# A change to a kernel

A Trainium2 kernel in raw Bass. Each change is traced through the code before it is run; then its result is given, and at the end why.

## The inputs

From the reference program:

~~~python
D_MODEL = 1024
BATCH = 1
SEQ = 1024
DEPTH = 1
DEC_BATCH = 8
DEC_SEQ = 1
PAST_LEN = 8192
PAGE_SIZE = 128
MIX_WIDTH = D_MODEL
HEAD_DIM = 64
RWKV_WIDTH = MIX_WIDTH // 2
RWKV_HEADS = RWKV_WIDTH // HEAD_DIM
RWKV_DECAY_LORA = 64
RWKV_A_LORA = 64
RWKV_GATE_LORA = 128
RWKV_GN_EPS = 64e-5
SWA_WIDTH = MIX_WIDTH - RWKV_WIDTH
SWA_HEADS = SWA_WIDTH // HEAD_DIM
SWA_KV_HEADS = 2
SWA_GROUP = SWA_HEADS // SWA_KV_HEADS
WINDOW = 128
ROPE_THETA = 10000.0
ATTN_SCALE = HEAD_DIM ** -0.5
D_FF = 2816
CONV_WIDTH = 3
NORM_EPS = 1e-6
MASK_VALUE = -1e30
RWKV_SIZES = (RWKV_WIDTH, RWKV_WIDTH, RWKV_WIDTH, RWKV_DECAY_LORA, RWKV_A_LORA, RWKV_GATE_LORA)
RWKV_COLS = sum(RWKV_SIZES)
SWA_SIZES = (SWA_WIDTH, SWA_KV_HEADS * HEAD_DIM, SWA_KV_HEADS * HEAD_DIM)
PROJ_COLS = RWKV_COLS + sum(SWA_SIZES)
kernel_name = 'hymba_rwkv7_swa_sink_convffn_step'
~~~

The reference program's inputs, by name, type and shape:

~~~text
x_prompt: float32 [1, 1024, 1024]
x_sample: float32 [8, 1, 1024]
state_rwkv_wkv: float32 [1, 8, 8, 64, 64]
state_rwkv_shift: float32 [1, 8, 1792]
cache_swa_k: float32 [1, 8, 128, 2, 64]
cache_swa_v: float32 [1, 8, 128, 2, 64]
state_ffn_conv: float32 [1, 8, 2, 5632]
c_prompt: float32 [1, 1024]
c_sample: float32 [8, 1024]
w_ada: float32 [1, 1024, 6144]
b_ada: float32 [1, 6144]
norm_pre_mix: float32 [1, 1024]
norm_post_mix: float32 [1, 1024]
norm_pre_ffn: float32 [1, 1024]
norm_post_ffn: float32 [1, 1024]
w_in: float32 [1, 1024, 2560]
rwkv_mu: float32 [1, 1792]
rwkv_w0: float32 [1, 512]
rwkv_w_up: float32 [1, 64, 512]
rwkv_a0: float32 [1, 512]
rwkv_a_up: float32 [1, 64, 512]
rwkv_g_up: float32 [1, 128, 512]
rwkv_k_k: float32 [1, 512]
rwkv_k_a: float32 [1, 512]
rwkv_r_k: float32 [1, 8, 64]
rwkv_ln_w: float32 [1, 512]
rwkv_ln_b: float32 [1, 512]
swa_sinks: float32 [1, 8]
w_out: float32 [1, 1024, 1024]
ffn_w_up: float32 [1, 1024, 5632]
ffn_conv_w: float32 [1, 3, 5632]
ffn_conv_b: float32 [1, 5632]
ffn_w_down: float32 [1, 2816, 1024]
~~~

## The kernel

This version passes the check below. Parts that the changes do not touch are left out, as marked.

~~~python
from contextlib import ExitStack
import numpy as np
import concourse.bass as bass
from concourse import mybir
F32 = mybir.dt.float32
F32R = mybir.dt.float32r
U32 = mybir.dt.uint32
BF16 = mybir.dt.bfloat16
ALU = mybir.AluOpType
ACT = mybir.ActivationFunctionType
AX = mybir.AxisListType
P = 128
D = 1024
KD = D // P
T = 1024
NS = 8
N = T + NS
# ... lines 18 to 26 left out
C = 64
# ... lines 28 to 30 left out
PO = 2
# ... lines 32 to 37 left out
BLK = 16
# ... lines 39 to 47 left out
def columns(table):
    at, n = {}, 0
    for name, width in table:
        at[name] = (n, n + width)
# ... lines 52 to 55 left out
def build_program(nc, io):
    ctx = ExitStack()
    with ctx:
# ... lines 59 to 82 left out
        (PT,), REM = place([("PT", [P, PC, PW], F32)], PT0)
# ... lines 84 to 88 left out
        (S4, PR, VA, Kf, Vf, KTs, kvrow, sS, sP, sPT, mx, nm, sk, den, rd), at = place([
            ("S4", [P, 4, 4, 2 * P], F32), ("PR", [P, 2, 4, 2, P], F32),
            ("VA", [P, NT, P], F32), ("Kf", [P, NS, P], F32), ("Vf", [P, NS, P], F32), ("KTs", [P, NS, P], F32),
            ("kvrow", [NS, 2, P], F32), ("sS", [P, 64], F32), ("sP", [64, P], F32), ("sPT", [P, 64], F32),
            ("mx", [P, 4, 4], F32), ("nm", [P, 4, 4], F32), ("sk", [P, 4, 4], F32), ("den", [P, 4, 4], F32),
            ("rd", [P, 4, 4], F32)], REM)
# ... lines 95 to 97 left out
        (VJ, EB, VI, BN, KN, vTm, LT, MkT, DA, dtmp), at = place([
            ("VJ", [P, 2, NCH, C], F32), ("EB", [P, N + 64], F32), ("VI", [P, 2, NCH, C], F32), ("BN", [P, 2, NCH, C], F32),
            ("KN", [P, 2, NCH, C], F32), ("vTm", [P, NCH, C], F32), ("LT", [P, NCH, C], F32), ("MkT", [P, NCH, C], F32),
            ("DA", [P, BLK, BLK], F32), ("dtmp", [P, 64], F32)], REM)
        assert at <= RING - 3 * 4 * T
        (UNI, KB, Dm, DT, MP), at = place([
            ("UNI", [P, 7, NCH, C], F32), ("KB", [P, NCH, C], F32), ("Dm", [P, NCH, C], F32), ("DT", [P, NCH, C], F32),
            ("MP", [P, NCH, C], F32)], RING - 3 * 4 * T)
        Aff, R, Alpha = (UNI[:, 0], UNI[:, 4]), (UNI[:, 1], UNI[:, 3]), UNI[:, 2]
        AFF_R, READS = (UNI[:, 0:2], UNI[:, 3:5]), (UNI[:, 1:3], UNI[:, 2:4])
        ST, ET = UNI[:, 5], UNI[:, 6]
        VJ, VI, BN, KN, vTm, LT, MkT, KB, Dm, DT, MP = (x[:] for x in (VJ, VI, BN, KN, vTm, LT, MkT, KB, Dm, DT, MP))
        bT, NbT = (BN[:, 0], BN[:, 1]), (BN[:, 1], BN[:, 0])
        kTm, NkT = (KN[:, 0], KN[:, 1]), (KN[:, 1], KN[:, 0])
        Bx, Beta = EB[:, 0:N], EB[:, 0:T].rearrange("p (u c) -> p u c", c=C)
# ... lines 113 to 115 left out
        (TE, DW, SMP), at = place([("TE", [P, BLK, 32], F32), ("DW", [P, BLK, BLK], F32),
            ("SMP", [P, NJ, 6, NS], F32)], FB)
        keep = nc.alloc_sbuf_tensor_at("keep", [P, T], BF16, offset=base + at)
        (V6, V32, Osm, sa), at = place([
            ("V6", [P, 6, HD], F32), ("V32", [P, 32], F32), ("Osm", [P, 32], F32), ("sa", [P, 32], F32)], at)
# ... lines 121 to 143 left out
        ps = ctx.enter_context(nc.psum_tensor("ps", [P, 8, 512], F32))
# ... lines 145 to 147 left out
        def param(name, n):
            return par[:, PARAM_AT[name][0] + n:PARAM_AT[name][0] + n + 1]
        def params(name):
            return par[:, PARAM_AT[name][0]:PARAM_AT[name][1]]
# ... lines 152 to 155 left out
        def col(first, n):
            return par[:, bass.ds(n + first, 1)]
# ... lines 158 to 163 left out
        ones, ident, bones = const("ones"), const("ident"), const("headsum")
# ... lines 165 to 170 left out
        sq_used = sem("sq_used")
        h_ready, h_hi, h_lo = sem("h_ready"), sem("h_hi"), sem("h_lo")
        w_hi, w_lo = sem("w_hi"), sem("w_lo")
        proj_ready, proj_out = sem("proj_ready"), sem("proj_out")
# ... lines 175 to 188 stand in the diff
            if j < 0:
                return [("decay", 0), ("sample", 0), ("rate", 0), ("sample", 1), ("norm", 0), ("sample", 2), ("kf", 0),
                        ("rkk", 0), ("sample", 3), ("kk", 0), ("bonus", 0), ("sample", 4), ("scan", 0), ("exps", 0),
# ... lines 192 to 204 stand in the diff
            of_chain = ("chain", "outer")
            if j == NJ:
                return [x for x in pieces if x[0] in of_chain]
            if j == 0:
                pieces = [x for x in pieces if x[0] not in of_chain]
            if j == NJ - 1:
                out, n = [], 0
                for x in pieces:
                    if x == ("chain", 7):
                        out.append(("turn_sample", 0))
                    if x[0] in PREP:
                        if x[0] not in ("decay", "rate", "scan", "bonus", "norm"):
# ... lines 217 to 221 left out
                pieces = out
            return pieces
        def half_count(j, half):
            return 2 * j + half + 1
        SIGNALS = {
            "unit_mm": {"values": ["p_values"], "p1a": ["p1a_mm"], "p1b": ["p1b_mm"], "p0": ["p0_mm"], "p2a": ["p2a_mm"],
                        "p2b": ["p2b_mm"], "W1": ["W1_mm"], "X": ["X_mm"], "J1": ["J1_mm"], "J2": ["J2_mm"], "J3": ["J3_mm"],
                        "Q": ["Q_mm"], "EO": ["EO_mm"], "AR": ["AR_mm"]},
            "unit_act": {"values": ["v_tokens"], "low": ["diag_out"], "p1b": ["bt_out"], "p0": ["at_out"], "p2b": ["kt_out"],
                         "W1": ["w1_out"], "spread": ["d_ready", "dt_ready"], "X": ["x_out"], "Q": ["q_out"],
                         "EO": ["e_out", "o_part"]},
            "unit_dve": {"low": ["md_out", "low_out"], "nbt": ["nbt_out"], "mnk": ["mkt_out", "nkt_out"],
                         "spread": ["d_turned", "dt_turned"], "J1": ["j1_out"], "J2": ["j2_out"], "J3": ["j3_out"],
# ... lines 235 to 249 left out
        def signal(name):
            return s(HOME[name])
        def nth(name, count):
            return s(HOME[name]), COUNTS[name][count - 1]
# ... lines 254 to 261 left out
        def _(sp):
            def dma(dst, src, signal):
                return nc.sync.dma_start(dst, src).then_inc(signal, 16)
# ... lines 265 to 381 left out
        def _(pe):
# ... lines 383 to 460 left out
            def values(i):
# ... lines 462 to 490 left out
            def sample_attention(n):
                if n == 0:
                    pe.wait_ge(s("cache_in"), 32)
                    pe.wait_ge(s("masked"), 2 * NT)
                    for b in range(NS):
                        mm = nc.tensor.transpose(ps[:, b // 4, (b % 4) * P:(b % 4 + 1) * P], Kf[:, b, :], ident)
                    mm.then_inc(s("sk_turns"), 1)
                elif n == 1:
                    pe.wait_ge(s("sk_turned"), 1)
                    for b in range(NS):
                        for kv in range(2):
                            h = slice(HD * kv, HD * kv + HD)
                            mm = nc.tensor.matmul(ps[:, 2 + kv, b * 4:b * 4 + 4], KTs[h, b, :],
                                                  PT[h, 14:18, PO + T + b], start=True, stop=True)
                    mm.then_inc(s("s_scored"), 1)
                elif n == 2:
                    pe.wait_ge(s("s_copied"), 1)
                    nc.tensor.transpose(ps[0:64, 0, 0:P], sS[:], ident).then_inc(s("s_turns"), 1)
                elif n == 3:
                    pe.wait_ge(s("s_probs"), 1)
                    nc.tensor.transpose(ps[:, 2, 0:64], sP[:], ident[0:64, 0:64]).then_inc(s("s_turns"), 1)
# ... lines 512 to 517 left out
                                                  start=True, stop=True)
                    mm.then_inc(s("s_valued"), 1)
                    pe.wait_ge(s("s_mixed"), 1)
            def by_head_sum(bank, src):
                for t in range(3):
# ... lines 523 to 541 stand in the diff
                    if j == 0:
                        pe.wait_ge(s("tanh_w"), 1)
                        pe.wait_ge(s("mixed"), NT)
                    else:
                        pe.wait_ge(*nth("v_tokens", j))
                    for t in range(3):
                        mm = nc.tensor.matmul(ps[:, 4 + t, 0:SL], lora[0:64, j * P:(j + 1) * P],
                                              PT[0:64, 12, PO + t * SL:PO + (t + 1) * SL], start=True, stop=True)
                    mm.then_inc(signal("p_decay"), 1)
                elif piece == "rate":
                    pe.wait_ge(*nth("sig_decay", j + 1))
                    for t in range(3):
                        mm = nc.tensor.matmul(ps[:, 4 + t, 0:SL], lora[64:P, j * P:(j + 1) * P],
                                              PT[64:P, 12, PO + t * SL:PO + (t + 1) * SL], start=True, stop=True)
                    mm.then_inc(signal("p_rate"), 1)
                elif piece == "norm":
                    pe.wait_ge(*nth("sig_rate", j + 1))
                    pe.wait_ge(*nth("k_square", j + 1))
                    by_head_sum(4, F3).then_inc(signal("p_norm"), 1)
                elif piece == "bonus":
                    pe.wait_ge(*nth("k_floor", j + 1))
                    pe.wait_ge(*nth("rkk", j + 1))
# ... lines 564 to 573 stand in the diff
                elif piece == "turn_sample":
                    pe.wait_ge(*nth("v_tokens", NJ))
                    pe.wait_ge(s("smp_ready"), NJ)
                    pe.wait_ge(*nth("exps", NJ))
                    for x in range(NJ):
                        mm = nc.tensor.transpose(ps[0:48, 6, x * P:(x + 1) * P], SMP[:, x].rearrange("p q b -> p (q b)"),
                                                 ident)
                    mm.then_inc(s("smp_turns"), 1)
                elif piece == "p1a":
                    if first:
                        pe.wait_ge(*nth("alpha", j + 1))
                        pe.wait_ge(*nth("beta", j + 1))
                        pe.wait_ge(*nth("ends_ready", j + 1))
                        if j >= 1:
# ... lines 588 to 650 stand in the diff
                    if j >= 1:
                        pe.wait_ge(s("o_done"), 2 * j)
                elif c == 1:
# ... lines 654 to 660 stand in the diff
                mm.then_inc(s("state_mm"), 1)
            def outer(j, half):
                if half == 0:
                    pe.wait_ge(s("state_ready"), NCH * (j + 1))
                else:
                    pe.wait_ge(s("o_done"), 2 * j + 1)
                for c in range(max(1, 8 * half), 8 * half + 8):
                    for h in HEADS:
                        mm = nc.tensor.matmul(ps[h, 7, c % 8 * C:c % 8 * C + C], ST[h, c - 1], R[j % 2][h, c],
                                              start=True, stop=True)
                mm.then_inc(s("outer_mm"), 1)
            for j in range(-1, NJ + 1):
                for piece, x in order(j):
                    if piece == "sample":
                        sample_attention(x)
                    elif piece == "chain":
                        chain(j - 1, x)
                    elif piece == "outer":
                        outer(j - 1, x)
# ... lines 680 to 682 left out
            for j in range(NJ):
                mm = nc.tensor.transpose(ps[:, 5, j * NS:(j + 1) * NS], OR[:, j * P:(j + 1) * P], ident[0:NS, 0:NS])
# ... lines 685 to 688 left out
            def gn_gate(j, bank):
# ... lines 690 to 693 left out
            def gn_mean(j, bank):
                by_head_sum(bank, PT[:, 8 + j, PO:PW]).then_inc(s("gn_mean"), 1)
            def gn_var(j, bank):
                pe.wait_ge(s("gn_square"), j + 1)
                by_head_sum(bank, XG[j]).then_inc(s("gn_var"), 1)
# ... lines 699 to 798 left out
        def _(act):
            mark = [0]
            def link(ins):
                mark[0] += 1
                ins.then_inc(act_step, 1)
# ... lines 804 to 810 left out
            def ada_out(g, bank):
# ... lines 812 to 814 left out
                nc.scalar.activation(ada_row[:], ps[:, bank, :], ACT.Copy).then_inc(s("ada_row"), 1)
# ... lines 816 to 827 left out
            def whi(slot2, slot4):
                nc.scalar.activation(spl[:, slot2, 0], raw[:, slot4], ACT.Copy).then_inc(w_hi, 1)
# ... lines 830 to 832 left out
            for k in range(KD):
                act.wait_ge(h_ready, k + 1)
                nc.scalar.activation(XS[:, k, 0], xT[:, k], ACT.Copy).then_inc(h_hi, 1)
            def evac(n):
                act.wait_ge(proj_ready, n + 1)
                nc.scalar.activation(slices(PT[:, ORDER[n], PO:PW]), three(n % 2), ACT.Copy).then_inc(proj_out, 1)
            for n in range(PC):
# ... lines 840 to 844 left out
                if n == 10:
                    act.wait_ge(s("shifted"), 1)
                    nc.scalar.activation(PT[0:64, 12, PO:PW], PT[0:64, 12, PO:PW], ACT.Tanh).then_inc(s("tanh_w"), 1)
                    act.wait_ge(s("shifted"), 2)
                    nc.scalar.activation(PT[:, 13, PO:PW], PT[:, 13, PO:PW], ACT.Sigmoid).then_inc(s("sig_g"), 1)
            act.wait_ge(s("shifted"), RC)
            for n in range(2):
                act.wait_ge(s("v_turns"), n + 1)
                nc.scalar.activation(VA[:, 4 * n:4 * n + 4, :], ps[:, 6 + n, :].rearrange("p (i c) -> p i c", c=P),
                                     ACT.Copy).then_inc(s("v_turned"), 1)
            act.wait_ge(s("kvrow_turned"), 1)
            nc.scalar.activation(kvrow[:], ps[0:NS, 6, 0:2 * P].rearrange("p (i c) -> p i c", c=P),
                                 ACT.Copy).then_inc(s("kvrow_ready"), 1)
# ... lines 858 to 865 left out
            def move(u):
# ... lines 867 to 871 left out
                nc.scalar.activation(PR[:, u % 2, :, kt, :],
                                     ps[:, 4:6, :].rearrange("p b (j k c) -> p (b j) k c", k=2, c=P)[:, :, kt, :],
                                     ACT.Copy).then_inc(s("probs_turned"), 1)
            def mixed_out(i):
                act.wait_ge(s("valued"), i + 1)
                nc.scalar.activation(PT[:, 14:18, PO + i * P:PO + (i + 1) * P],
                                     ps[:, 6, :].rearrange("p (j c) -> p j c", c=P),
                                     ACT.Copy).then_inc(s("mixed"), 1)
# ... lines 880 to 890 left out
            def sample_attention(n):
                if n == 0:
                    act.wait_ge(s("sk_turns"), 1)
                    nc.scalar.activation(KTs[:], ps[:, 0:2, :].rearrange("p b (i c) -> p (b i) c", c=P),
                                         ACT.Copy).then_inc(s("sk_turned"), 1)
                elif n == 1:
                    act.wait_ge(s("s_scored"), 1)
                    nc.scalar.activation(sS[:].rearrange("p (b v g) -> p v b g", v=2, g=4),
                                         ps[:, 2:4, 0:32].rearrange("p v (b g) -> p v b g", g=4), ACT.Copy).then_inc(s("s_copied"), 1)
# ... lines 900 to 903 left out
                elif n == 3:
                    act.wait_ge(s("s_turns"), 2)
                    nc.scalar.activation(sPT[:], ps[:, 2, 0:64], ACT.Copy).then_inc(s("s_turned"), 1)
                elif n == 4:
                    act.wait_ge(s("s_valued"), 1)
                    nc.scalar.activation(PT[:, 14:18, PO + T:PW], ps[:, 1, 0:32].rearrange("p (b j) -> p j b", j=4),
                                         ACT.Copy).then_inc(s("s_mixed"), 1)
            def piece_of(piece, j, x):
                half = x // 2 if piece in QUARTERS else x
                par, n = j % 2, half_count(j, half)
                u = slice(8 * half, 8 * half + 8)
                side = const("side")
# ... lines 916 to 921 left out
                elif piece == "rate":
# ... lines 923 to 932 left out
                    nc.scalar.activation(F3, PT[:, 4 + j, PO:PW], ACT.Square, scale=param("rwkv_k_k", j)
# ... lines 934 to 937 left out
                elif piece == "norm":
# ... lines 939 to 942 left out
                elif piece == "exps":
                    act.wait_ge(*nth("scan", j + 1))
# ... lines 945 to 947 left out
                    nc.scalar.activation(R[par].rearrange("p u c -> p (u c)"), F0[:, 0:T], ACT.Exp, scale=-KAPPA)
                    nc.scalar.activation(Bx[:, 0:T], F0[:, 0:T], ACT.Exp, scale=KAPPA)
                    nc.scalar.activation(SMP[:, j, 1, :], F0[:, T:N], ACT.Exp, scale=-KAPPA).then_inc(signal("exps"), 1)
                elif piece == "values":
# ... lines 952 to 959 stand in the diff
                elif piece == "low":
                    act.wait_ge(*nth("p1a_mm", n))
                    nc.scalar.activation(MdA[:, u], two_wide(half)[:, :, 1 - par, 0:32], ACT.Identity, scale=side[:, 0:1]
# ... lines 963 to 979 stand in the diff
                        act.wait_ge(*nth(turned, j + 1))
                        nc.scalar.activation(dst[:, :, 0:32], src, ACT.Identity, scale=side[:, 0:1])
                        nc.scalar.activation(dst[:, :, 32:C], src, ACT.Identity, scale=side[:, 1:2]
# ... lines 983 to 989 stand in the diff
                                         ).then_inc(signal("q_out"), 1)
                elif piece == "EO":
                    act.wait_ge(*nth("EO_mm", n))
                    if j >= 1:
# ... lines 994 to 1001 stand in the diff
                        sample_attention(x)
                    elif piece not in ("chain", "outer", "solve") and tells(piece, x):
                        piece_of(piece, j + 1 if piece in PREP else j, x)
            act.wait_ge(s("or_turns"), 1)
            nc.scalar.activation(PT[:, 8:12, PO + T:PW], ps[:, 5, 0:4 * NS].rearrange("p (j b) -> p j b", b=NS),
                                 ACT.Copy).then_inc(s("o_sample"), 1)
            def gn_square(j):
                act.wait_ge(s("centred"), j + 1)
                nc.scalar.activation(XG[j], PT[:, j, PO:PW], ACT.Square).then_inc(s("gn_square"), 1)
# ... lines 1011 to 1017 left out
            def mix_hi(k, row, signal):
                nc.scalar.activation(XS[:, k, 0], PT[:, row, PO:PW], ACT.Copy).then_inc(s(signal), 1)
# ... lines 1020 to 1046 left out
            for n in range(KD):
# ... lines 1048 to 1053 left out
                nc.scalar.activation(slices(MO[:, n]), three(n % 2), ACT.Copy).then_inc(s("out_out"), 1)
# ... lines 1055 to 1061 left out
            def w3(m_slot, in_count, used):
# ... lines 1063 to 1065 left out
                nc.scalar.activation(spl3[:, m_slot, 0], raw3[:, m_slot], ACT.Copy).then_inc(s("w3_hi"), 1)
# ... lines 1067 to 1070 left out
            for k in range(KD):
                act.wait_ge(s("h2_ready"), k + 1)
                nc.scalar.activation(XS[:, k, 0], MO[:, k], ACT.Copy).then_inc(s("h2_hi"), 1)
# ... lines 1074 to 1081 left out
            def gate_up(pair, slot):
# ... lines 1083 to 1085 left out
                nc.scalar.activation(act2[:, slot, 0], G[:], ACT.Copy).then_inc(s("g_hi"), 1)
# ... lines 1087 to 1122 left out
        def _(pool):
# ... lines 1124 to 1129 left out
            nc.gpsimd.memset(keep[:, 0:T:C], 0.0).then_inc(s("sets"), 1)
            def small_copies(j):
                pool.wait_ge(*nth("kf", j + 1))
                pool.wait_ge(*nth("kk", j + 1))
                for n, src in ((0, F3), (2, F4), (3, F1), (4, PT[:, j, PO:PW]), (5, PT[:, 8 + j, PO:PW])):
                    ins = nc.gpsimd.tensor_copy(SMP[:, j, n, :], src[:, T:N])
                ins.then_inc(s("smp_ready"), 1)
            def whole_decay(j):
# ... lines 1138 to 1140 left out
                nc.gpsimd.tensor_tensor(Aff[j % 2], const("eye").unsqueeze(1).broadcast_to([P, NCH, C]),
                                        R[j % 2][:, :, C - 1:C].broadcast_to([P, NCH, C]), ALU.mult).then_inc(s("aff"), 1)
            def solve(j, part):
# ... lines 1144 to 1165 left out
            def add_squares(src, total, count, added):
                for k in range(KD - 1):
# ... lines 1168 to 1170 left out
                    else:
                        pool.wait_ge(s("sq_added"), added + k)
                        nc.gpsimd.tensor_tensor(total, total, src(k), ALU.add).then_inc(s("sq_added"), 1)
            def scale(dst, src, by):
                for k in range(POOL_FROM, KD):
                    nc.gpsimd.tensor_tensor(dst[:, k, 0:T], src[:, k, 0:T], by[:, 0:T], ALU.mult).then_inc(s("scaled"), 1)
# ... lines 1177 to 1190 left out
        def _(dve):
            mark, past = [0], [0]
            def link(ins):
                mark[0] += 1
                ins.then_inc(dve_step, 1)
# ... lines 1196 to 1202 left out
            for k in range(KD):
# ... lines 1204 to 1206 left out
                else:
                    dve.wait_ge(sq_used, k)
                    nc.vector.tensor_tensor(sqA_sum, sqA_sum, sqA[k % 2], ALU.add).then_inc(sq_used, 1)
# ... lines 1210 to 1220 left out
            for k in range(KD):
                ins = nc.vector.tensor_tensor(xT[:, k], xT[:, k], rs[:], ALU.mult)
# ... lines 1223 to 1231 left out
            def low(k):
# ... lines 1233 to 1238 left out
            for k in range(KD):
                nc.vector.tensor_scalar(xT[:, k, 0:T], xT[:, k, 0:T], gs1[:, k, 0:1], mod[:, k, 0:1],
                                        ALU.mult, ALU.add).then_inc(h_ready, 1)
# ... lines 1242 to 1245 left out
            nc.vector.memset(PT[:, :, 0:PO], 0.0).then_inc(mod_ready, 1)
            dve.wait_ge(mod_ready, 1)
            def rotate(c, n):
# ... lines 1249 to 1252 left out
                nc.vector.tensor_tensor(x, dif[:, 0], dif[:, 1], ALU.add).then_inc(s("rotated"), 1)
            def shift(c):
# ... lines 1255 to 1258 left out
                nc.vector.scalar_tensor_tensor(x, d, param("rwkv_mu", c), x, ALU.mult, ALU.add).then_inc(s("shifted"), 1)
# ... lines 1260 to 1280 left out
            def mask_max(u):
# ... lines 1282 to 1288 left out
                nc.vector.scalar_tensor_tensor(S4[:, v, :, lo:], sc, SCALE, win, ALU.mult, ALU.add).then_inc(s("masked"), 1)
# ... lines 1290 to 1317 left out
            nc.vector.tensor_scalar(sc_mod[:], params("rwkv_k_a"), -1.0, 1.0, ALU.mult, ALU.add).then_inc(s("sc_ready"), 1)
# ... lines 1319 to 1339 left out
            def piece_of(piece, j, x):
                half = x // 2 if piece in QUARTERS else x
                par, n = j % 2, half_count(j, half)
                r, k, v = (PT[:, c + j, PO:PW] for c in (0, 4, 8))
                u = slice(8 * half, 8 * half + 8)
                side, half_of = const("side"), const("half")
                if piece == "scan":
# ... lines 1347 to 1349 left out
                    nc.vector.tensor_tensor_scan(F0[:, 0:T], keep[:], F0[:, 0:T], 0.0, ALU.mult, ALU.add
                                                 ).then_inc(signal("scan"), 1)
                elif piece == "kf":
                    dve.wait_ge(*nth("k_rate", j + 1))
                    nc.vector.tensor_tensor(F4, F4, k, ALU.mult).then_inc(signal("kf"), 1)
                elif piece == "rkk":
                    dve.wait_ge(*nth("kf", j + 1))
                    if j == 0:
                        dve.wait_ge(s("mixed"), NT)
                    else:
                        dve.wait_ge(*nth("p1b_mm", 2 * j))
                    nc.vector.scalar_tensor_tensor(Bx, r, param("rwkv_r_k", j), F4, ALU.mult, ALU.mult
                                                   ).then_inc(signal("rkk"), 1)
# ... lines 1363 to 1370 left out
                elif piece == "alpha":
# ... lines 1372 to 1374 left out
                    nc.vector.scalar_tensor_tensor(Alpha[:, :, 1:C], unit(F3)[:, :, 1:C], -1.0, R[par][:, :, 0:C - 1],
                                                   ALU.mult, ALU.mult)
                    nc.vector.tensor_scalar(Alpha[:, :, 0:1], unit(F3)[:, :, 0:1], -1.0, None, ALU.mult
                                            ).then_inc(signal("alpha"), 1)
# ... lines 1379 to 1385 stand in the diff
                    nc.vector.tensor_tensor(Beta, unit(F1), Beta, ALU.mult).then_inc(signal("beta"), 1)
                elif piece == "ends":
                    dve.wait_ge(*nth("alpha", j + 1))
                    dve.wait_ge(s("aff"), j + 1)
                    nc.vector.tensor_tensor(R[par], unit(r), R[par], ALU.mult).then_inc(signal("ends_ready"), 1)
                elif piece == "low":
# ... lines 1392 to 1394 left out
                    reads = two_wide(half)[:, :, 1 - par]
                    nc.vector.scalar_tensor_tensor(MdA[:, u], reads[:, :, 32:C], side[:, 1:2], MdA[:, u], ALU.mult, ALU.add
                                                   ).then_inc(signal("md_out"), 1)
                    nc.vector.tensor_tensor(LT[:, u], reads, all8(const("beyond")), ALU.mult).then_inc(signal("low_out"), 1)
                elif piece == "nbt":
                    nc.vector.tensor_tensor(NbT[par][:, u], two_wide(half)[:, :, par], all8(const("upto")), ALU.mult
                                            ).then_inc(signal("nbt_out"), 1)
                elif piece == "mnk":
                    dve.wait_ge(*nth("p2a_mm", n))
                    nc.vector.tensor_tensor(MkT[:, u], two_wide(half)[:, :, 1 - par], all8(const("after")), ALU.mult
                                            ).then_inc(signal("mkt_out"), 1)
                    nc.vector.tensor_tensor(NkT[par][:, u], two_wide(half)[:, :, par], all8(const("upto")), ALU.mult
                                            ).then_inc(signal("nkt_out"), 1)
                elif piece == "turn" and x == 0:
# ... lines 1409 to 1411 left out
                elif piece == "turn":
# ... lines 1413 to 1415 left out
                    nc.vector.scalar_tensor_tensor(DA[:], TE[:, :, BLK:2 * BLK], half_of[:, 1:2], DA[:], ALU.mult, ALU.add
# ... lines 1417 to 1421 left out
                elif piece == "spread":
                    done = D_STEPS - 4
                    for md, src, told in ((MdA, DW[:].rearrange("p r x -> p x r"), "d_turned"), (MdB, DW[:], "dt_turned")):
# ... lines 1425 to 1429 left out
                                                    ).then_inc(s("d_step"), 1)
                        done += 2
                        d_wait(j, done)
                        nc.vector.transpose(md.rearrange("p c (z y) -> p y z c", z=2), TE[:].rearrange("p q r -> p (q r)")
# ... lines 1434 to 1445 stand in the diff
                    dve.wait_ge(s("states_out"), 16 * j)
                nc.vector.tensor_copy(ST[:, c], ps[:, 7, 0:C]).then_inc(s("state_ready"), 1)
            def outer(j, half):
                first = C if half == 0 else 0
                dve.wait_ge(s("outer_mm"), half_count(j, half))
                dve.wait_ge(*nth("o_part", half_count(j, half)))
                o = PT[:, 8 + j, PO + 512 * half + first:PO + 512 * half + 512]
                nc.vector.tensor_tensor(o, ps[:, 7, first:512], o, ALU.add).then_inc(s("o_done"), 1)
# ... lines 1454 to 1457 left out
            def sample(n):
# ... lines 1459 to 1461 left out
                elif n == 1:
                    link(nc.vector.tensor_reduce(sa[:], sTmp, AX.X, ALU.add))
# ... lines 1464 to 1471 left out
                elif n == 6:
                    link(nc.vector.tensor_tensor(sWKV, sWKV, sTmp, ALU.add))
                elif n == 7:
                    link(nc.vector.tensor_tensor(sTmp, sWKV, over_v(4), ALU.mult))
                elif n == 8:
                    nc.vector.tensor_reduce(Osm[:], sTmp, AX.X, ALU.add).then_inc(s("sample_o"), 1)
# ... lines 1478 to 1491 left out
            def centre(j):
                dve.wait_ge(s("gn_mean"), j + 1)
                nc.vector.scalar_tensor_tensor(slices(PT[:, j, PO:PW]), three(min(j, 1)), -1.0 / HD,
                                               slices(PT[:, 8 + j, PO:PW]), ALU.mult, ALU.add).then_inc(s("centred"), 1)
# ... lines 1496 to 1543 left out
            for k in range(KD):
# ... lines 1545 to 1548 left out
                nc.vector.scalar_tensor_tensor(X2[:, k, 0:T], MO[:, k, 0:T], gate[:, 0, k, 0:1], X2[:, k, 0:T], ALU.mult,
                                               ALU.add).then_inc(s("x1_ready"), 1)
# ... lines 1551 to 1564 left out
            for k in range(KD):
# ... lines 1566 to 1569 left out
                nc.vector.tensor_scalar(MO[:, k, 0:T], MO[:, k, 0:T], gs2[:, k, 0:1], mod[:, 24 + k, 0:1], ALU.mult,
                                        ALU.add).then_inc(s("h2_ready"), 1)
# ... lines 1572 to 1583 left out
            nc.vector.tensor_tensor(conv_add[:], conv_add[:], cu, ALU.add).then_inc(s("g_done"), 1)
# ... lines 1585 to 1656 left out
            for k in range(KD):
# ... lines 1658 to 1661 left out
                nc.vector.scalar_tensor_tensor(acc[:, k, 0:T], acc[:, k, 0:T], gate[:, 1, k, 0:1], X1[:, k, 0:T], ALU.mult,
                                               ALU.add).then_inc(s("y_ready"), 1)
def _consts():
# ... lines 1665 to 1680 left out
    low = np.arange(BLK)[:, None] > np.arange(BLK)[None, :]
# ... lines 1682 to 1684 left out
    half = HD // 2
# ... lines 1686 to 1765 left out
~~~

## The check

Each version is built for the chip and then run in the instruction-level simulator with its race detector on. The run must end, and the outputs must be finite and agree with the reference within bounds. A version can fail by a data race, a semaphore race, a deadlock, NaN or inf, wrong values, a read of memory that it has not written, or a refusal by the build. The simulator fills memory that was never written with NaN and refuses most reads of bytes that still belong to an earlier tile. The race detector takes semaphore waits and drains, with what follows from them, as order. Queue order serves between TensorE's matmuls and transposes, except in the row-tile case below; on another engine it does not order a compute instruction's write after an earlier compute instruction's read, whatever the distance. It also counts as data races, when nothing orders them, two engines on one PSUM bank and 32-partition quadrant, reads included; two matmuls from different row tiles of one tiling mode into one bank and quadrant; and two Pool instructions in which different Q7 cores both read or both write the same 16 partitions, the cores being counted from each operand's start partition. A wait on an engine's compute instruction covers its earlier compute instructions. Most reads of SBUF or PSUM bytes last written under another tensor's name are refused, padding included.

## Change 1, to the kernel above

~~~diff
--- before.py
+++ after.py
@@ -175,14 +175,20 @@
         S = {}
         def two_wide(half):
             return ps[:, 2 * half:2 * half + 2, :].rearrange("p b (c x s) -> p (b c) x s", x=2, s=C)
-        def one_wide(bank):
-            return ps[:, bank, :].rearrange("p (c s) -> p c s", s=C)
+        def narrow(half, side):
+            return ps[:, 2 * half:2 * half + 2, 256 * side:256 * side + 256].rearrange("p z (u s) -> p z u s", s=C)
+        def by_parity(x):
+            return x.rearrange("p (z u) c -> p z u c", z=2)
+        def place_of(c):
+            return 8 * (c // 8) + 4 * (c % 2) + c % 8 // 2
+        def bank_of(c):
+            return 2 * (c // 8) + c % 2
         HEADS = (slice(0, HD), slice(HD, P))
         SAMPLE_STEPS = 9
         PREP = ("decay", "rate", "norm", "kf", "rkk", "kk", "bonus", "scan", "exps", "alpha", "kappa", "beta",
                 "ends")
         QUARTERS = ("p1a", "p2a", "Q", "EO", "AR")
-        ONCE = ("values", "p2b", "W1")
+        ONCE = ("values",)
         def tells(piece, x):
             return x % 2 == 1 if piece in QUARTERS + ONCE else True
         def order(j):
@@ -192,13 +198,13 @@
                         ("alpha", 0), ("kappa", 0), ("beta", 0), ("ends", 0)]
             def quarters(name):
                 return [(name, x) for x in range(4)]
-            pieces = [("p1a", 0), ("chain", 0), ("p1a", 1), ("chain", 1), ("p1a", 2), ("low", 0), ("chain", 2), ("p1a", 3),
-                      ("chain", 3), ("nbt", 0), ("values", 0), ("chain", 4), ("low", 1), ("values", 1), ("turn", 0),
-                      ("chain", 5), ("p1b", 0), ("turn", 1), ("solve", 0), ("chain", 6), ("p0", 0), ("nbt", 1), ("chain", 7),
-                      ("p1b", 1), ("chain", 8), ("p0", 1), ("decay", 0), ("chain", 9), ("p2a", 0), ("chain", 10),
-                      ("p2a", 1), ("rate", 0), ("chain", 11), ("p2a", 2), ("mnk", 0), ("chain", 12), ("p2a", 3), ("chain", 13),
-                      ("kf", 0), ("norm", 0), ("chain", 14), ("p2b", 0), ("mnk", 1), ("chain", 15), ("p2b", 1), ("outer", 0),
-                      ("W1", 0), ("W1", 1), ("spread", 0), ("outer", 1), ("rkk", 0), ("scan", 0), ("X", 0), ("X", 1),
+            pieces = [("p1a", 0), ("p1a", 1), ("chain", 0), ("p1a", 2), ("low", 0), ("chain", 1), ("p1a", 3), ("chain", 2),
+                      ("nbt", 0), ("values", 0), ("chain", 3), ("low", 1), ("values", 1), ("turn", 0), ("chain", 4), ("p1b", 0),
+                      ("p0", 0), ("chain", 5), ("turn", 1), ("solve", 0), ("nbt", 1), ("chain", 6), ("p1b", 1), ("p0", 1),
+                      ("chain", 7), ("decay", 0), ("chain", 8), ("p2a", 0), ("p2a", 1), ("chain", 9), ("mnk", 0), ("p2a", 2),
+                      ("p2a", 3), ("chain", 10), ("rate", 0), ("chain", 11), ("mnk", 1), ("p2b", 0), ("chain", 12), ("p2b", 1),
+                      ("kf", 0), ("chain", 13), ("W1", 0), ("W1", 1), ("chain", 14), ("norm", 0), ("chain", 15), ("outer", 0),
+                      ("outer", 1), ("spread", 0), ("scan", 0), ("rkk", 0), ("X", 0), ("X", 1),
                       ("J1", 0), ("J1", 1), ("kk", 0), ("bonus", 0), ("J2", 0), ("J2", 1), ("J3", 0), ("J3", 1), ("exps", 0),
                       ("Q", 0), ("Q", 1), ("alpha", 0), ("Q", 2), ("Q", 3), ("kappa", 0), ("beta", 0)]
             pieces += quarters("EO") + [("ends", 0)] + quarters("AR")
@@ -523,19 +529,21 @@
                     mm = nc.tensor.matmul(ps[:, bank + t, 0:SL], bones, src[:, t * SL:(t + 1) * SL],
                                           start=True, stop=True)
                 return mm
+            def at_place(x):
+                return lambda h, c: x[h, place_of(c)]
             def piece_of(piece, j, x):
                 half = x // 2 if piece in QUARTERS else x
                 first = x % 2 == 0 or piece not in QUARTERS
                 par, n = j % 2, half_count(j, half)
-                def unit_product(first_bank, stationary, moving):
-                    per = 4 if piece in QUARTERS else 8
-                    for c in range(per * x, per * x + per):
-                        for h in HEADS:
-                            m = moving(h, c)
+                chunks = range(4 * x, 4 * x + 4) if piece in QUARTERS else range(8 * x, 8 * x + 8)
+                def unit_product(side, stationary, moving, crossed):
+                    for c in chunks:
+                        for g in range(2):
+                            m = moving(HEADS[g], c)
                             w = m.shape[1] * (m.shape[2] if len(m.shape) == 3 else 1)
-                            at = c % per * w
-                            mm = nc.tensor.matmul(ps[h, first_bank + c % 8 // per, at:at + w], stationary[h, c], m,
-                                                  start=True, stop=True)
+                            at = 256 * side + c % 8 // 2 * w
+                            mm = nc.tensor.matmul(ps[HEADS[g ^ (crossed and c % 2)], bank_of(c), at:at + w],
+                                                  stationary(HEADS[g], c), m, start=True, stop=True)
                     if tells(piece, x):
                         mm.then_inc(signal(piece + "_mm"), 1)
                 if piece == "decay":
@@ -564,10 +572,10 @@
                     by_head_sum(4, Bx).then_inc(signal("p_bonus"), 1)
                 elif piece == "values":
                     pe.wait_ge(*nth("bonus", j + 1))
-                    for c in range(8 * x, 8 * x + 8):
-                        for h in HEADS:
-                            mm = nc.tensor.matmul(ps[h, 4 + c // 8, (c % 8) * C:(c % 8 + 1) * C],
-                                                  PT[h, 8 + j, PO + c * C:PO + (c + 1) * C], ident[h, h],
+                    for c in chunks:
+                        for g in range(2):
+                            mm = nc.tensor.matmul(ps[HEADS[g ^ c % 2], 4 + c % 2, c // 2 * C:c // 2 * C + C],
+                                                  PT[HEADS[g], 8 + j, PO + c * C:PO + (c + 1) * C], ident[HEADS[g], HEADS[g]],
                                                   start=True, stop=True)
                     if tells(piece, x):
                         mm.then_inc(signal("p_values"), 1)
@@ -588,63 +596,60 @@
                             pe.wait_ge(*nth("ar_out", n - 2))
                         else:
                             pe.wait_ge(s("s_mixed"), 1)
-                    unit_product(2 * half, Beta, lambda h, c: READS[par][h, :, c])
+                    unit_product(0, lambda h, c: Beta[h, c], lambda h, c: READS[par][h, :, c], 1)
                 elif piece == "p1b":
                     pe.wait_ge(s("aff"), j + 1)
                     pe.wait_ge(*nth("low_out", n))
                     pe.wait_ge(*nth("nbt_out", n))
-                    unit_product(2 * half, Beta, lambda h, c: Aff[par][h, c])
+                    unit_product(0, lambda h, c: Beta[h, c], lambda h, c: Aff[par][h, c], 1)
                 elif piece == "p0":
-                    unit_product(2 * half + 1, Alpha, lambda h, c: ident[h, h])
+                    unit_product(1, lambda h, c: Alpha[h, c], lambda h, c: ident[h, h], 1)
                 elif piece == "p2a":
                     if first:
                         pe.wait_ge(*nth("kappa", j + 1))
                         pe.wait_ge(*nth("bt_out", n))
                         pe.wait_ge(*nth("at_out", n))
-                    unit_product(2 * half, KB, lambda h, c: READS[par][h, :, c])
+                    unit_product(0, lambda h, c: KB[h, c], lambda h, c: READS[par][h, :, c], 1)
                 elif piece == "p2b":
-                    pe.wait_ge(*nth("nkt_out", 2 * j + 1))
-                    unit_product(half, KB, lambda h, c: Aff[par][h, c])
+                    pe.wait_ge(*nth("nkt_out", n))
+                    unit_product(0, lambda h, c: KB[h, c], lambda h, c: Aff[par][h, c], 1)
                 elif piece == "W1":
-                    pe.wait_ge(*nth("nkt_out", 2 * j + 2))
+                    pe.wait_ge(*nth("kt_out", n))
                     pe.wait_ge(*nth("v_tokens", j + 1))
-                    unit_product(2 + half, MkT, lambda h, c: vTm[h, c])
+                    unit_product(1, at_place(MkT), at_place(vTm), 0)
                 elif piece == "X":
-                    pe.wait_ge(*nth("kt_out", j + 1))
+                    pe.wait_ge(*nth("w1_out", n))
                     pe.wait_ge(*nth("d_ready", j + 1))
-                    unit_product(half, LT, lambda h, c: Dm[h, c])
+                    unit_product(0, at_place(LT), at_place(Dm), 0)
                 elif piece == "J1":
-                    pe.wait_ge(*nth("w1_out", j + 1))
                     pe.wait_ge(*nth("dt_ready", j + 1))
                     pe.wait_ge(*nth("x_out", n))
-                    unit_product(2 + half, MP, lambda h, c: DT[h, c])
+                    unit_product(1, at_place(MP), at_place(DT), 0)
                 elif piece == "J2":
                     pe.wait_ge(*nth("j1_out", n))
-                    unit_product(half, MP, lambda h, c: LT[h, c])
+                    unit_product(0, at_place(MP), at_place(LT), 0)
                 elif piece == "J3":
                     pe.wait_ge(*nth("j2_out", n))
-                    unit_product(2 + half, MP, lambda h, c: MkT[h, c])
+                    unit_product(1, at_place(MP), at_place(MkT), 0)
                 elif piece == "Q":
                     if first:
-                        pe.wait_ge(*nth("j2_out", 2 * j + 2))
                         pe.wait_ge(*nth("j3_out", n))
-                    unit_product(2 * half, LT, lambda h, c: VI[h, :, c])
+                    unit_product(0, at_place(LT), lambda h, c: VI[h, :, place_of(c)], 0)
                 elif piece == "EO":
                     if first:
                         pe.wait_ge(*nth("q_out", n))
-                    for c in range(4 * x, 4 * x + 4):
-                        out = slice(c % 4 * P, c % 4 * P + P)
-                        for h in HEADS:
-                            nc.tensor.matmul(ps[h, 2 * half + c % 8 // 4, out], VJ[h, 1, c], BN[h, :, c], start=True, stop=False)
-                        for h in HEADS:
-                            mm = nc.tensor.matmul(ps[h, 2 * half + c % 8 // 4, out], vTm[h, c], KN[h, :, c],
-                                                  start=False, stop=True)
+                    for term, (stat, mov) in enumerate(((VJ[:, 1], BN), (vTm, KN))):
+                        for c in chunks:
+                            for g in range(2):
+                                mm = nc.tensor.matmul(ps[HEADS[g ^ c % 2], bank_of(c), c % 8 // 2 * P:c % 8 // 2 * P + P],
+                                                      stat[HEADS[g], place_of(c)], mov[HEADS[g], :, place_of(c)],
+                                                      start=(term == 0), stop=(term == 1))
                     if tells(piece, x):
                         mm.then_inc(signal("EO_mm"), 1)
                 elif piece == "AR":
                     if first:
                         pe.wait_ge(*nth("o_part", n))
-                    unit_product(2 * half, VJ[:, 0], lambda h, c: BN[h, :, c])
+                    unit_product(0, at_place(VJ[:, 0]), lambda h, c: BN[h, :, place_of(c)], 1)
             def chain(j, c):
                 if c == 0:
                     pe.wait_ge(*nth("e_out", 2 * j + 2))
@@ -654,7 +659,7 @@
                     pe.wait_ge(*nth("ar_out", 2 * j + 2))
                 pe.wait_ge(s("state_ready"), NCH * j + c)
                 for h in HEADS:
-                    mm = nc.tensor.matmul(ps[h, 7, 0:C], ET[h, c], ident[h, h], start=True, stop=(c == 0))
+                    mm = nc.tensor.matmul(ps[h, 7, 0:C], ET[h, place_of(c)], ident[h, h], start=True, stop=(c == 0))
                 if c >= 1:
                     for h in HEADS:
                         mm = nc.tensor.matmul(ps[h, 7, 0:C], Aff[j % 2][h, c], ST[h, c - 1], start=False, stop=True)
@@ -952,8 +957,8 @@
                     act.wait_ge(*nth("p_values", j + 1))
                     if j >= 1:
                         act.wait_ge(*nth("EO_mm", 2 * j))
-                    nc.scalar.activation(vTm, ps[:, 4:6, :].rearrange("p b (i c) -> p (b i) c", c=C),
-                                         ACT.Copy).then_inc(signal("v_tokens"), 1)
+                    nc.scalar.activation(vTm.rearrange("p (e z u) c -> p z e (u c)", e=2, z=2),
+                                         ps[:, 4:6, :].rearrange("p z (e x) -> p z e x", e=2), ACT.Copy).then_inc(signal("v_tokens"), 1)
                 elif piece == "turn_sample":
                     act.wait_ge(s("smp_turns"), 1)
                     nc.scalar.activation(SM48, ps[0:48, 6, :], ACT.Copy).then_inc(s("sm48_ready"), 1)
@@ -963,17 +968,17 @@
                                          ).then_inc(signal("diag_out"), 1)
                 elif piece == "p1b":
                     act.wait_ge(*nth("p1b_mm", n))
-                    nc.scalar.activation(bT[par][:, u], one_wide(2 * half), ACT.Copy).then_inc(signal("bt_out"), 1)
+                    nc.scalar.activation(by_parity(bT[par][:, u]), narrow(half, 0), ACT.Copy).then_inc(signal("bt_out"), 1)
                 elif piece == "p0":
                     act.wait_ge(*nth("p0_mm", n))
-                    nc.scalar.activation(VI[:, 0, u], one_wide(2 * half + 1), ACT.Copy).then_inc(signal("at_out"), 1)
+                    nc.scalar.activation(by_parity(VI[:, 0, u]), narrow(half, 1), ACT.Copy).then_inc(signal("at_out"), 1)
                 elif piece == "p2b":
-                    act.wait_ge(*nth("p2b_mm", j + 1))
-                    nc.scalar.activation(kTm[par], ps[:, 0:2, :].rearrange("p b (c s) -> p (b c) s", s=C), ACT.Copy
+                    act.wait_ge(*nth("p2b_mm", n))
+                    nc.scalar.activation(by_parity(kTm[par][:, u]), narrow(half, 0), ACT.Copy
                                          ).then_inc(signal("kt_out"), 1)
                 elif piece == "W1":
-                    act.wait_ge(*nth("W1_mm", j + 1))
-                    nc.scalar.activation(VI[:, 1], ps[:, 2:4, :].rearrange("p b (c s) -> p (b c) s", s=C), ACT.Copy
+                    act.wait_ge(*nth("W1_mm", n))
+                    nc.scalar.activation(by_parity(VI[:, 1, u]), narrow(half, 1), ACT.Copy
                                          ).then_inc(signal("w1_out"), 1)
                 elif piece == "spread":
                     for dst, src, turned, told in ((Dm, MdA, "d_turned", "d_ready"), (DT, MdB, "dt_turned", "dt_ready")):
@@ -983,7 +988,7 @@
                                              ).then_inc(signal(told), 1)
                 elif piece == "X":
                     act.wait_ge(*nth("X_mm", n))
-                    nc.scalar.activation(MP[:, u], one_wide(half), ACT.Copy).then_inc(signal("x_out"), 1)
+                    nc.scalar.activation(by_parity(MP[:, u]), narrow(half, 0), ACT.Copy).then_inc(signal("x_out"), 1)
                 elif piece == "Q":
                     act.wait_ge(*nth("Q_mm", n))
                     nc.scalar.activation(VJ[:, :, u].rearrange("p x u c -> p u x c"), two_wide(half), ACT.Copy
@@ -994,8 +999,8 @@
                         act.wait_ge(s("state_mm"), NCH * j)
                     out = two_wide(half)
                     nc.scalar.activation(ET[:, u], out[:, :, par], ACT.Copy).then_inc(signal("e_out"), 1)
-                    o = PT[:, 8 + j, PO + half * 512:PO + half * 512 + 512].rearrange("p (u c) -> p u c", c=C)
-                    nc.scalar.activation(o, out[:, :, 1 - par], ACT.Copy).then_inc(signal("o_part"), 1)
+                    o = PT[:, 8 + j, PO + half * 512:PO + half * 512 + 512].rearrange("p (u z c) -> p z u c", z=2, c=C)
+                    nc.scalar.activation(o, by_parity(out[:, :, 1 - par]), ACT.Copy).then_inc(signal("o_part"), 1)
             for j in range(-1, NJ + 1):
                 for piece, x in order(j):
                     if piece == "sample":
@@ -1379,7 +1384,7 @@
                 elif piece == "kappa":
                     dve.wait_ge(*nth("exps", j + 1))
                     if j >= 1:
-                        dve.wait_ge(*nth("p2b_mm", j))
+                        dve.wait_ge(*nth("p2b_mm", 2 * j))
                     nc.vector.tensor_tensor(KB, unit(F4), Beta, ALU.mult).then_inc(signal("kappa"), 1)
                 elif piece == "beta":
                     dve.wait_ge(*nth("kappa", j + 1))
@@ -1434,12 +1439,15 @@
                                             ).then_inc(signal(told), 1)
                 elif piece in ("J1", "J2", "J3"):
                     dve.wait_ge(*nth(piece + "_mm", n))
-                    nc.vector.tensor_tensor((MkT if piece == "J2" else LT)[:, u], one_wide(half + (0 if piece == "J2" else 2)),
-                                            DT[:, u], ALU.add).then_inc(signal(piece.lower() + "_out"), 1)
+                    nc.vector.tensor_tensor(by_parity((MkT if piece == "J2" else LT)[:, u]), narrow(half, int(piece != "J2")),
+                                            by_parity(DT[:, u]), ALU.add).then_inc(signal(piece.lower() + "_out"), 1)
                 elif piece == "AR":
                     dve.wait_ge(*nth("AR_mm", n))
-                    dst = AFF_R[par][:, :, u].rearrange("p x u c -> p u x c")
-                    nc.vector.tensor_tensor(dst, two_wide(half), dst, ALU.add).then_inc(signal("ar_out"), 1)
+                    for z in range(2):
+                        dst = AFF_R[par][:, :, 8 * half + z:8 * half + 8:2].rearrange("p x u c -> p u x c")
+                        ins = nc.vector.tensor_tensor(dst, ps[:, 2 * half + z, :].rearrange("p (u x s) -> p u x s", x=2, s=C), dst,
+                                                      ALU.add)
+                    ins.then_inc(signal("ar_out"), 1)
             def chain(j, c):
                 dve.wait_ge(s("state_mm"), j * NCH + c + 1)
                 if c == 0 and j >= 1:
~~~

### Trace

1. Hunks in order.
 - Helpers: `one_wide` goes. `narrow(half, side)` (256 columns in each of two banks), `by_parity`, `place_of` and `bank_of` come. `ONCE` shrinks to `values`.
 - `order`: the pieces are rearranged, among them `("p1b", 0), ("p0", 0)` and `("p1b", 1), ("p0", 1)`.
 - PE: `unit_product` takes a side and a crossing; `values`, p1a to AR, EO and `chain` address by `place_of`. Waits for p2b, W1, X, J1 and Q change.
 - ACT: evacuations of vTm, p1b, p0, p2b, W1, X and `o_part` change views.
 - DVE: the kappa wait becomes `2 * j`; the J pieces use `narrow`; AR splits in two by bank.

2. Index maps. `place_of(c)` = 8*(c//8) + 4*(c%2) + c%8//2: chunks 0..7 give 0,4,1,5,2,6,3,7, and 15 gives 15. `bank_of` gives 0,1,0,1,... for the first half and 2,3,... for the second. Chunk 5 of a narrow product lands at bank 1, column 256*side + 2*64. `by_parity` views places as (z u), so z=1, u=2 is place 6, which is `place_of(5)`. For `values`, chunk 13 goes to bank 5, column block 6; the view (e z u) puts it at e=1, z=1, u=2, place 14, which is `place_of(13)`. The layouts agree.

3. Do different row tiles meet in one bank and quadrant? Crossed: even c sends g to `HEADS[g]` in an even bank, odd c sends g to `HEADS[1-g]` in an odd bank, so each pair has one row tile within a product. At p2b to W1 the odd bank changes mapping; W1 waits `nth("kt_out", n)`, which follows `p2b_mm`. At Q to EO the wait is `q_out`, and at EO to AR it is `o_part`. Those transitions are ordered by the printed waits.

4. Head swap. In the pieces stored by place, odd chunks hold head 1 on partitions 0-63. W1 through Q stay uncrossed; EO and AR cross back with `g ^ c % 2` and `crossed` = 1. For `o`, u and z address time chunk 2u+z, matching the parity order. `ET[h, place_of(c)]` in `chain` fits the bank-ordered write of ET. The head mapping is consistent.

5. Narrow pieces share banks now: is every evacuation ordered against the next product in those banks? W1 (side 1) waits kt_out n; X waits w1_out n; J1 waits x_out n; J2 waits j1_out n; J3 waits j2_out n; Q waits j3_out n. Each closes its predecessor for the same half.

6. p1b and p0 remain. The removed form was `unit_product(2 * half, Beta, ...)` and `unit_product(2 * half + 1, Alpha, ...)`: banks 0 and 1 for half 0, different banks. The new form is side 0 and side 1 of both banks: chunks 0..7 of p1b fill banks 0 and 1, columns 0-255, and those of p0 fill banks 0 and 1, columns 256-511.
 PE runs `("p1b", 0)` then directly `("p0", 0)`. The p0 branch is one line, `unit_product(1, lambda h, c: Alpha[h, c], ...)`, with no wait. p1b's last matmul increments `p1b_mm`.
 ACT: `act.wait_ge(*nth("p1b_mm", n))`, then an activation reading `narrow(half, 0)`, banks 0 and 1 on all 128 partitions. At j=0, half=0, n=1 the wait is satisfied by the first p1b signal, while 16 p0 matmuls follow into the same two banks.
 Could ACT's wait cover p0? p0 signals separately, through `p0_mm`, issued after p1b's. Could PE be held until `bt_out`? The first wait on it is in p2a, after p0. Nothing orders the ACT read against the p0 writes. The Trainium skill's PSUM page says TensorE writing and ScalarE reading one bank and quadrant collide even at disjoint columns. This is a bank conflict on the first unit, and again at half 1 (banks 2, 3).

7. EO: does the new loop nest keep each accumulation? Before, each chunk's second product came after its own first. Now term 0 runs for all four chunks of a quarter. For x=0, bank 0 takes c=0 at columns 0-127 with `start=True`, then c=2 at columns 128-255 with `start=True`. By the PSUM page, a first matmul clears the written bits of the whole bank in its quadrant, so c=2 clears c=0's bits. Term 1 for c=0, with `start=False`, then overwrites: the `VJ[:, 1]` by BN part is lost, while c=2 accumulates. At x=1, chunks 4 and 6 repeat this: 4 loses its first term. In bank 1 the same happens to chunks 1 and 5. On the chip, chunks of every unit would come out finite and wrong in ET and in o.

8. Remaining places. `AR` on DVE: bank 2*half+z, columns (u x s), into chunks 8*half+z, step 2: four chunks of two 64-column parts, matching the crossed AR product. Its second instruction carries the increment and a wait on it covers the first. PSUM supplies one input, SBUF the other, which is legal. `kappa` waits `p2b_mm` 2*j, both halves of unit j-1, so KB is not overwritten early. Pieces p2b and W1 now tell per half, and n is `half_count`; the COUNTS construction is left out, and nothing printed contradicts it.

9. Deadlock? In the new order W1 follows p2b with kt_out coming from ACT in the same list, and X still follows spread. `rkk` precedes `bonus`, and `scan` precedes `exps`. The printed pieces show no cycle; some waits are left out.

10. Weighing. Two faults stand. The p0 product beside the p1b evacuation is an unordered PE write and ACT read of the same banks on every schedule, in the first unit, before any EO. The lost EO term would give wrong values on the chip. The forecast is a data race, in the form of a PSUM bank conflict.

Verdict before the run: it fails with a data race (chance of passing: 2 in 100).

### Result

The version failed with a data race.

~~~text
PsumBankConflict: PSUM bank conflict (core 0): Activation READ(ps) and the earlier PE WRITE(ps) both use PSUM bank 0, partitions 0-31, and nothing orders them: the earlier instruction is PE instruction #2048 and engine Activation is only synchronized with PE instructions through #2035.
Prior Instruction I-2747 :  PE Matmult out=[dt.float32@ps_set+448:[[4096, 64], [1, 64]]] in=[dt.float32@cst_49_set:[[909, 64], [1, 64]], dt.float32@UNI_97_set+2432:[[7168, 64], [1, 64]]] start_tensor_calc=True stop_tensor_calc=True tile_size=(64, 64) tile_position=(0, 0) 
Current Instruction I-7302 : ACT Activation wait:S[unit_mm]>=4 out=[dt.float32@BN_90_set:[[2048, 128], [1, 512]]] in=[dt.float32@ps_set:[[4096, 128], [512, 2], [1, 256]], 0, 1, 0] func=ActivationFunctionType.Copy  update:S[unit_act]++1
~~~

## Trying a fix

Step 6 found this: PE #2048 is `p0` chunk 6 (448 = 256 + 3 * 64), against I-7302, the `bt_out` copy, synchronized through #2035. `p0` must wait for `bt_out`. Step 7's EO fault also stands; each chunk needs both terms before its bank's next start.

~~~diff
--- before.py
+++ after.py
@@ -604,4 +604,5 @@
                     unit_product(0, lambda h, c: Beta[h, c], lambda h, c: Aff[par][h, c], 1)
                 elif piece == "p0":
+                    pe.wait_ge(*nth("bt_out", n))
                     unit_product(1, lambda h, c: Alpha[h, c], lambda h, c: ident[h, h], 1)
                 elif piece == "p2a":
@@ -639,6 +640,6 @@
                     if first:
                         pe.wait_ge(*nth("q_out", n))
-                    for term, (stat, mov) in enumerate(((VJ[:, 1], BN), (vTm, KN))):
-                        for c in chunks:
+                    for c in chunks:
+                        for term, (stat, mov) in enumerate(((VJ[:, 1], BN), (vTm, KN))):
                             for g in range(2):
                                 mm = nc.tensor.matmul(ps[HEADS[g ^ c % 2], bank_of(c), c % 8 // 2 * P:c % 8 // 2 * P + P],
~~~

The wait orders every `p0` write after the ACT read of the same half, and ACT needs only `p1b_mm` to reach it, so no cycle arises. In EO the term loop now sits inside the chunk loop, so no start falls between a chunk's two terms; row tiles keep their quadrants. No signal count or space changes. The remaining risk is a hazard of the new order in lines left out, such as the waits of `alpha` and `exps`. Chance of passing: 83 in 100.

The patched version passed the check.

The run passed with both hunks together; neither was tested alone, and the patched version was not run on a chip. It bears out the wait on `bt_out` as a cure and shows no deadlock. The price is the overlap of each half's `p0` product with the `bt_out` copy. The other place to mend is ACT's `p1b` branch, by a wait on `p0_mm`. The shared banks and the new order stay.

## Why change 1 failed

The rule that decides the case is the check's: two engines on one PSUM bank and 32-partition quadrant must be ordered, reads included. The Trainium skill's PSUM page agrees that disjoint columns do not help, with error 1004 and mostly wrong read data. A run on a chip would be harmed when the two overlap. Before the change, `one_wide(2 * half)` and `one_wide(2 * half + 1)` kept the two products in separate banks.

The trace in hindsight. One line of step 1 is false: only W1 to AR, with EO, and `chain` use `place_of`; `values` and p1a to p2b index their operands by c. Step 6 decided it and holds. Half 1, in banks 2 and 3, was not reached by the failing run; the one patched line covers both halves.

Step 7's second fault follows from the has_written rule on the PSUM page. The failing run stopped before any EO, so no run showed it by itself. The patched version does not have it: `for c in chunks` is now the outer loop, so both terms of a chunk finish before the next `start=True` in its bank.

Step 9 left waits open because lines were left out; the patched version keeps the order printed, and its run ended, so no deadlock lay there.

To carry over. When a re-layout puts two products into different columns of one PSUM bank and quadrant, check that the reader of the first waits, directly or through other waits, for the matmuls of the second, or that these wait for the reader, and that no chunk's `start=True` falls between another chunk's terms in that bank and quadrant.
